# A change to a kernel

A Trainium2 kernel in raw Bass. Each change is traced through the code before it is run; then its result is given, and at the end why.

## The inputs

From the reference program:

~~~python
D_MODEL = 1024
BATCH = 1
SEQ = 1024
DEPTH = 1
CHUNK = 64
BLOCK = 128
N_META = 16
FRONT = BLOCK
META_START = FRONT - N_META
N_MIXERS = 3
SB_DIM = 128
SB_HEADS = D_MODEL // SB_DIM
DIFF_DIM = 128
DIFF_HEADS = D_MODEL // (2 * DIFF_DIM)
SWA_DIM = 64
SWA_Q_HEADS = D_MODEL // SWA_DIM
SWA_KV_HEADS = SWA_Q_HEADS // 8
SWA_GROUP = SWA_Q_HEADS // SWA_KV_HEADS
WINDOW = 128
WINDOW_CHUNKS = WINDOW // CHUNK
D_FF = 2816
ROPE_THETA = 10000.0
RMS_EPS = 1e-5
NEG = -1e30
HI = lax.Precision.HIGHEST
kernel_name = "hybrid_stickbreak_diff_swa_macaron"
_drawn_inputs = setup_inputs
def setup_inputs(seed: int = 0) -> dict:
    key = jax.random.key(seed)
    ks = jax.random.split(key, 19)
    n_sb = len(range(0, DEPTH, N_MIXERS))
    n_diff = len(range(1, DEPTH, N_MIXERS))
    n_swa = len(range(2, DEPTH, N_MIXERS))
    def normal(k, shape, scale):
        return scale * jax.random.normal(k, shape, jnp.float32)
    def gain(k, shape):
        return 1.0 + 0.02 * jax.random.normal(k, shape, jnp.float32)
    swa_cols = (SWA_Q_HEADS + 2 * SWA_KV_HEADS) * SWA_DIM
    return {
        "x": normal(ks[0], (BATCH, SEQ, D_MODEL), 1.0),
        "meta_tokens": normal(ks[1], (N_META, D_MODEL), 1.0),
        "ffn1_norm": gain(ks[2], (DEPTH, D_MODEL)),
        "ffn1_w_in": normal(ks[3], (DEPTH, D_MODEL, 2 * D_FF), D_MODEL ** -0.5),
        "ffn1_w_out": normal(ks[4], (DEPTH, D_FF, D_MODEL), D_FF ** -0.5),
        "mix_norm": gain(ks[5], (DEPTH, D_MODEL)),
        "ffn2_norm": gain(ks[6], (DEPTH, D_MODEL)),
        "ffn2_w_in": normal(ks[7], (DEPTH, D_MODEL, 2 * D_FF), D_MODEL ** -0.5),
        "ffn2_w_out": normal(ks[8], (DEPTH, D_FF, D_MODEL), D_FF ** -0.5),
        "sb_w_qkv": normal(ks[9], (n_sb, D_MODEL, 3 * SB_HEADS * SB_DIM), D_MODEL ** -0.5),
        "sb_w_o": normal(ks[10], (n_sb, SB_HEADS * SB_DIM, D_MODEL), D_MODEL ** -0.5),
        "diff_w_qkv": normal(ks[11], (n_diff, D_MODEL, 3 * DIFF_HEADS * 2 * DIFF_DIM), D_MODEL ** -0.5),
        "diff_lambda": normal(ks[12], (n_diff, 4, DIFF_DIM), 0.1),
        "diff_subln": gain(ks[13], (n_diff, 2 * DIFF_DIM)),
        "diff_w_o": normal(ks[14], (n_diff, DIFF_HEADS * 2 * DIFF_DIM, D_MODEL), D_MODEL ** -0.5),
        "swa_w_qkv": normal(ks[15], (n_swa, D_MODEL, swa_cols), D_MODEL ** -0.5),
        "swa_sinks": normal(ks[16], (n_swa, SWA_Q_HEADS), 0.5),
        "swa_w_o": normal(ks[17], (n_swa, SWA_Q_HEADS * SWA_DIM, D_MODEL), D_MODEL ** -0.5),
        "final_norm": gain(ks[18], (D_MODEL,)),
    }
def setup_inputs(seed=0):
    import zlib
    import numpy as np
    out = dict(_drawn_inputs(seed))
    spreads = {}
    factors = {'meta_tokens': 3.045,
     'ffn1_norm': 6.193,
     'mix_norm': 4.176,
     'ffn2_norm': 8.0,
     'final_norm': 2.901}
    for name, (base, spread) in spreads.items():
        noise = np.random.default_rng([zlib.crc32(name.encode()), seed]).standard_normal(out[name].shape)
        drawn = base * np.exp(spread * noise) if base else spread * noise
        out[name] = __import__('jax').numpy.asarray(drawn.astype(out[name].dtype))
    for name, factor in factors.items():
        out[name] = (out[name] * factor).astype(out[name].dtype)
    return out
~~~

## The kernel

This version passes the check below. Parts that the changes do not touch are left out, as marked.

~~~python
from contextlib import ExitStack
import concourse.bass as bass
from concourse import mybir
F32 = mybir.dt.float32
F32R = mybir.dt.float32r
ALU = mybir.AluOpType
ACT = mybir.ActivationFunctionType
P = 128
BANK = 512
FRAMES, META, D_MODEL = 1024, 16, 1024
TOKENS = FRAMES + META
KT = D_MODEL // P
D_FF = 2816
FF_TILES = D_FF // P
HK = KT // 2
HEADS = 8
# ... lines 17 to 21 left out
FFN1, QKV, FFN2 = range(3)
HALF = (TOKENS // 2, TOKENS // 2, FRAMES // 2)
UNIT_CHUNKS = (2, 2, 1)
BLOCKS = (FF_TILES, 3 * HEADS // 2, FF_TILES)
UNITS = tuple(blocks - 1 for blocks in BLOCKS)
PRODUCTS = 7
# ... lines 28 to 34 left out
REGION_OF = ((0, 1, 2, 3, 4, 5, 6, 3), (0, 6, 4, 2, 1, 5, 3, 2), (0, 1, 3, 4, 2, 5, 6, 4))
# ... lines 36 to 48 left out
META_TILE = FRAMES // P
HIDDEN_PAIRS = 10
GROUPS = HIDDEN_PAIRS // 2
DOWN_UNITS = GROUPS * HK
DOWN_ORDER = (0, 1, 3, 2, 4, 5, 6)
DOWN_FREE = (1, 1, 2, 2, 3, 6, 7)
MADE_ALL, HI_ALL, LO_ALL, LO_POOL_ALL = 4 * HIDDEN_PAIRS, 7 * HIDDEN_PAIRS, 4 * HIDDEN_PAIRS, 3 * HIDDEN_PAIRS
SUMS_CLEARED = 3
TAKEN_ALL = SUMS_CLEARED + PRODUCTS * DOWN_UNITS
SUMS_ALL = 1 + 3 * HK
# ... lines 59 to 65 left out
S = len(STEPS)
# ... lines 67 to 77 left out
    at, end = t0 * P, min(t1 * P, TOKENS)
# ... lines 79 to 115 left out
def build(nc, x, meta, gains_in, w1_in, w1_out, w2_in, w2_out, w_qkv, w_o, g_final, out):
    ctx = ExitStack()
    with ctx:
# ... lines 119 to 129 left out
        scratch = sbuf("scratch", [P, 8320], F32)
# ... lines 131 to 138 left out
        psum = ctx.enter_context(nc.psum_tensor("psum", [P, 8, BANK], F32))
        hidden_dram = nc.dram_tensor("hidden", (2 * P, TOKENS), F32).ap()
        pairs_dram = nc.dram_tensor("pairs", (PRODUCTS * PAIR_ROWS, TOKENS), F32).ap()
        qkv_dram = nc.dram_tensor("qkv", (3 * HEADS * P, META + TOKENS), F32).ap()[:, META:]
        def piece(arena, at, *dims):
            size = 1
            for n in dims:
                size *= n
            flat = arena[:, at:at + size]
            if len(dims) == 2:
                return flat.rearrange("p (a b) -> p a b", a=dims[0])
            if len(dims) == 3:
                return flat.rearrange("p (a b c) -> p a b c", a=dims[0], b=dims[1])
            if len(dims) == 4:
                return flat.rearrange("p (a b c d) -> p a b c d", a=dims[0], b=dims[1], c=dims[2])
            return flat
# ... lines 155 to 160 left out
        def part(n, name, k):
            if name in ("B11", "T1"):
                return flat(n, scratch[:, 5672 + k * HALF[n]:5672 + (k + 1) * HALF[n]])
            v, low = {"B21": (1, 0), "B12": (1, 1), "T3": (1, 1), "B22": (5, 0), "T2": (5, 0), "T4": (5, 1)}[name]
            at = (low * HK + k) * HALF[n]
# ... lines 166 to 182 stand in the diff
        raw_v = piece(scratch, 3592, TOKENS)
        raw_k = piece(scratch, 5672, TOKENS)
        raw_q = piece(scratch, 6712, FRAMES)
        raw_wo = [piece(scratch, at, HEADS, P) for at in (5672, 6712)]
        out_tiles = piece(scratch, 0, 4, D_MODEL)
        gain_row = piece(scratch, 4096, D_MODEL)
        square_out = piece(scratch, 6144, 2, BANK)
# ... lines 190 to 206 left out
        wd = {n: piece(region(REGION_OF[n][4]), 0, 2, 2, D_MODEL) for n in (FFN1, FFN2)}
        hid = {n: [piece(region(REGION_OF[n][5]), at, 2, TOKENS) for at in (0, 2 * TOKENS)] for n in (FFN1, FFN2)}
# ... lines 209 to 227 left out
        squared, summed, root_taken, rstd = sem("squared"), sem("summed"), sem("root_taken"), sem("rstd")
        norms = [{name: sem(f"norm{n}_{name}") for name in ("un", "hi", "lo", "lo_pool")} for n in range(3)]
        ffns = [{name: sem(f"ffn{n}_{name}") for name in
                 ("p_loaded", "p_hi", "p_lo", "p_used", "p_gate", "p_up", "w_loaded", "mixed", "w_hi", "w_lo", "used", "x_copied", "y", "w", "c22", "c21", "c12",
                  "silu0", "stored") + (("silu1", "hid0", "hid1", "d_loaded", "h_loaded", "d_hi", "h_hi",
                                         "d_lo", "h_lo", "down", "added") if n != QKV else ())}
                for n in range(3)]
        made, pair_hi, pair_lo, pair_lo_pool = sem("made"), sem("pair_hi"), sem("pair_lo"), sem("pair_lo_pool")
        stored_first, stored_second = sem("stored_first"), sem("stored_second")
        stored_high, stored_last = sem("stored_high"), sem("stored_last")
        taken, sums_added = sem("taken"), sem("sums_added")
# ... lines 239 to 270 left out
        def _(sp_eng):
# ... lines 272 to 282 left out
            def load_first(n):
                sp_eng.wait_ge(ffns[n]["p_lo"], 4)
                for i, src in enumerate(weight_blocks(n, 1)):
                    sp_eng.dma_start(raw_gu[:, i], src).then_inc(ffns[n]["w_loaded"], 16)
            def load_weights(n, u):
# ... lines 288 to 290 left out
                sp_eng.dma_start(raw_gu[:, 0], gate).then_inc(s["w_loaded"], 16)
                sp_eng.wait_ge(s["w_lo"], PRODUCTS * u - 2)
                sp_eng.dma_start(raw_gu[:, 1], up).then_inc(s["w_loaded"], 16)
            def store_plain(n):
# ... lines 295 to 300 left out
                for done, count, tile, begin, src in parts_of:
                    rows = (qkv_dram if n == QKV else hidden_dram)[tile * P:(tile + 1) * P, begin:begin + half]
                    sp_eng.wait_ge(s[done], count)
                    sp_eng.dma_start(rows, src[:, 0:half]).then_inc(s["stored"], 16)
            def store_last(n):
                s, half = ffns[n], HALF[n]
                sp_eng.wait_ge(s["hid0"], UNITS[n])
                sp_eng.dma_start(hidden_dram[P:2 * P, 0:half], u0[:, 0:half]).then_inc(s["stored"], 16)
                sp_eng.wait_ge(s["hid1"], UNITS[n])
                sp_eng.dma_start(hidden_dram[P:2 * P, half:2 * half], c22[:, 0:half]).then_inc(s["stored"], 16)
            def store_part(n, name, pair, low, src, ready, count, stored):
                half, v = HALF[n], PART_OF.index(name)
                rows = pairs_dram[bass.ds(pair * P + v * PAIR_ROWS, P), low * half:(low + 1) * half]
                sp_eng.wait_ge(ready, count)
                sp_eng.dma_start(rows, src[:, 0:half]).then_inc(stored, 16)
            def store_first(n, pair):
                hi, lo = HI_ALL * (n // 2) + 7 * pair, LO_ALL * (n // 2) + 4 * pair
                store_part(n, "B11", pair, 0, x1, pair_hi, hi + 1, stored_first)
# ... lines 319 to 334 stand in the diff
                store_part(n, "T3", pair, 1, r1, pair_lo_pool, lo + 1, stored_last)
                store_part(n, "T2", pair, 1, r0, pair_lo_pool, lo + 2, stored_last)
                store_part(n, "T4", pair, 1, x3, pair_lo_pool, lo + 3, stored_last)
            def pairs_stored(n, pairs):
                all_of = HIDDEN_PAIRS * (n // 2) + pairs
                sp_eng.wait_ge(stored_second, 64 * all_of)
                sp_eng.wait_ge(stored_high, 32 * all_of)
                sp_eng.wait_ge(stored_last, 64 * all_of)
            def store_qkv(u):
                s, half = ffns[QKV], HALF[QKV]
                for done, tile, begin, src in (("silu0", 0, half, g0), ("c22", BLOCKS[QKV], 0, g1),
# ... lines 346 to 348 left out
                    sp_eng.dma_start(rows, src[:, 0:half]).then_inc(s["stored"], 16)
            def load_down_weights(n, u, group, d, j):
                w_out = (w1_out, None, w2_out)[n]
                for far in range(2):
                    src = w_out[bass.ds(group * (4 * P) + P, 4 * P), (d + HK * far) * P:(d + HK * far + 1) * P]
                    sp_eng.dma_start(raw_b[j][:, far], src.rearrange("(k p) d -> p k d", p=P))\
                        .then_inc(ffns[n]["w_loaded"], 16)
# ... lines 356 to 361 left out
            def load_down(n):
                s, w_out = ffns[n], (w1_out, None, w2_out)[n]
                for i, tile in enumerate((0, FF_TILES - 1)):
                    sp_eng.dma_start(raw_d[:, i], w_out[tile * P:(tile + 1) * P, :]).then_inc(s["d_loaded"], 16)
            def load_hidden(n):
                s = ffns[n]
                rows = hidden_dram[:, 0:2 * HALF[n]].rearrange("(t p) d -> p t d", p=P)
                sp_eng.dma_start(raw_h[:, :, 0:2 * HALF[n]], rows).then_inc(s["h_loaded"], 16)
            def ffn(n):
                s, first_down = ffns[n], PRODUCTS * UNITS[n]
                load_first(n)
                store_plain(n)
                load_weights(n, 1)
                with sp_eng.Fori(0, HIDDEN_PAIRS - 1) as i:
                    load_weights(n, 2 * i + 2)
# ... lines 377 to 383 stand in the diff
                def room_free(products):
                    sp_eng.wait_ge(s["used"], PRODUCTS * (UNITS[n] - 1) + products)
                sp_eng.wait_ge(s["w_lo"], PRODUCTS * (UNITS[n] - 1) + 5)
                sp_eng.wait_ge(s["mixed"], 4 * UNITS[n])
# ... lines 388 to 402 stand in the diff
                load_pairs(n, 0, 0, (6,))
                store_last(n)
                pairs_stored(n, HIDDEN_PAIRS)
                def next_weights(u, group, d):
                    sp_eng.wait_ge(s["w_lo"], first_down + PRODUCTS * (u + 1))
                    sp_eng.wait_ge(s["w_loaded"], 32 * UNITS[n] + 32 * (u + 2))
                    load_down_weights(n, u + 2, group + (d + 2) // HK, (d + 2) % HK, d % 2)
                with sp_eng.Fori(0, GROUPS // 2) as i:
                    for room in range(2):
                        group = 2 * i + room
                        sp_eng.wait_ge(s["used"], first_down + PRODUCTS * HK * group)
                        for d, places in enumerate(((0, 1), (2, 3), (4, 5), (6,))):
                            next_weights(HK * group + d, group, d)
                            load_pairs(n, group + 1, 1 - room, places)
                u = DOWN_UNITS - HK
                next_weights(u, GROUPS - 1, 0)
# ... lines 419 to 425 stand in the diff
            sp_eng.dma_start(gains[:], gains_in[:, :, :]).then_inc(gains_loaded, 16)
            for t in range(1, META_TILE + 1):
                load_x(t)
            load_plain(FFN1)
            ffn(FFN1)
            def load_k(hd):
                rows_of = qkv_dram[bass.ds((hd + HEADS) * P, P), :]
# ... lines 433 to 440 left out
            def load_v(hd):
                rows_of = qkv_dram[bass.ds((hd + 2 * HEADS) * P, P), :]
# ... lines 443 to 459 left out
            sp_eng.wait_ge(ffns[QKV]["stored"], 64 * UNITS[QKV])
# ... lines 461 to 463 left out
            sp_eng.wait_ge(ffns[QKV]["stored"], 64 * BLOCKS[QKV])
# ... lines 465 to 474 left out
            sp_eng.wait_ge(sums_added, 2 * SUMS_ALL)
# ... lines 476 to 489 left out
        def _(pool):
# ... lines 491 to 505 left out
            def plain_weights(n):
                for i, (half, up) in enumerate(PLAIN_SLOT):
                    slot = ring[:, PLAIN_SLOT[half, up]]
                    pool.wait_ge(ffns[n]["p_hi"], i + 1)
                    nc.gpsimd.tensor_tensor(slot[:, 1], (a11, a12, a21, a22)[2 * half + up],
                                            slot[:, 0].bitcast(F32), ALU.subtract).then_inc(ffns[n]["p_lo"], 1)
            def rows_lo(n, v):
                for k in range(HK):
                    ins = inputs(n, v)
                    pool.wait_ge(norms[n]["hi"], hi_count(v, k))
# ... lines 516 to 518 left out
            def units(n):
# ... lines 520 to 525 left out
                pool.wait_ge(s["w_loaded"], 32)
# ... lines 527 to 540 left out
                mix(s2, a12, s2, ALU.subtract)
                weight_lo(n, 5, 5)
                weight_lo(n, 3, 6)
                for at, v in enumerate((0, 6, 1, 2, 4, 5)):
# ... lines 545 to 553 stand in the diff
                else:
                    with pool.Fori(0, HIDDEN_PAIRS - 1) as i:
# ... lines 556 to 564 stand in the diff
                    nc.gpsimd.tensor_tensor(raw[:, 0:half].bitcast(F32R), raw[:, 0:half], high[:, 0:half], ALU.subtract)\
                        .then_inc(pair_lo_pool, 1)
            def last_weight_lo(n, v, count):
                slot = ring[:, SLOT_OF[v]]
                pool.wait_ge(ffns[n]["w_hi"], PRODUCTS * (UNITS[n] - 1) + count)
                nc.gpsimd.tensor_tensor(slot[:, 1], {3: s3, 6: s2}[v], slot[:, 0].bitcast(F32), ALU.subtract)\
                    .then_inc(ffns[n]["w_lo"], 1)
            def down(n):
                s, half = ffns[n], HALF[n]
                def weights_lo(u, j):
                    for k, v in enumerate(DOWN_ORDER):
                        slot = slot_b(j, k)
                        pool.wait_ge(s["w_hi"], PRODUCTS * (u + UNITS[n]) + k + 1)
# ... lines 578 to 585 stand in the diff
                        weights_lo(HK * group + d + 1, (d + 1) % 2)
# ... lines 587 to 600 stand in the diff
                cols = slice(part * half, (part + 1) * half)
                pool.wait_ge(done, 2 * hd + part + 1)
                nc.gpsimd.tensor_tensor(dst[:, 1, cols], src[:, cols], dst[:, 0, cols].bitcast(F32), ALU.subtract)\
                    .then_inc(lo, 1)
            def split_wo(dt):
                pool.wait_ge(wo_hi, dt + 1)
                nc.gpsimd.tensor_tensor(wo[dt][:, 1], raw_wo[dt % 2], wo[dt][:, 0].bitcast(F32), ALU.subtract)\
                    .then_inc(wo_lo, 1)
            def head(hd, j, last=False):
                for s in range(S):
                    at, n = step_cols(s)
                    row = row_part(s, at, n)
                    behind = row_part(s, at + 1, n)
                    pool.wait_ge(left, S * hd + s + 1)
                    if first_step(s):
                        key = row[:, 0:1]
                        nc.gpsimd.tensor_tensor(key, key, key, ALU.subtract)
                        row, behind = row[:, 1:], behind[:, 1:]
                    else:
                        pool.wait_ge(weights, S * hd + s)
                    nc.gpsimd.tensor_tensor(row, row, behind, ALU.subtract).then_inc(weights, 1)
# ... lines 622 to 632 left out
            pool.wait_ge(ffns[QKV]["w_lo"], PRODUCTS * UNITS[QKV])
            nc.gpsimd.memset(scratch[:, 0:21 * P], 0.0).then_inc(const_set, 1)
# ... lines 635 to 644 left out
        def _(act):
# ... lines 646 to 653 left out
            def split_rows(n, v):
                for k in range(HK):
# ... lines 656 to 660 left out
                    elif v == 1:
                        act.wait_ge(norms[n]["un"], STEPS_TO["T4"] + k + 1)
                    elif v == 5:
                        lo_made(act, n, 1, k)
                    nc.scalar.activation(flat(n, inputs(n, v)[:, 0, k]), part(n, PART_OF[v], k), ACT.Copy)\
                        .then_inc(norms[n]["hi"], 1)
            def norm_halves(n, tile_ready, orders=(range(KT), range(KT))):
# ... lines 668 to 674 stand in the diff
                    sums = banks(n, NORM_BANKS[n][c])
                    nc.scalar.activation(sums, sums, ACT.Sqrt, scale=1.0 / D_MODEL, bias=eps[:, 0:1])\
                        .then_inc(root_taken, 1)
# ... lines 678 to 691 stand in the diff
                    if n == FFN1 and c == 0:
                        plain_weights(n)
                    if n == FFN1 and c == 1:
                        split_rows(n, 0)
                    root(c)
                split_rows(n, 4)
                if n == FFN1:
# ... lines 699 to 702 left out
            def early_weights(n):
                act.wait_ge(ffns[n]["w_loaded"], 32)
                weight_hi(n, 0)
                weight_hi(n, 4)
            def plain_weights(n):
# ... lines 708 to 710 left out
                elif n == QKV:
                    act.wait_ge(ffns[FFN1]["used"], PRODUCTS * (UNITS[FFN1] + DOWN_UNITS))
# ... lines 713 to 716 left out
            def units(n):
# ... lines 718 to 721 left out
                def copy_x(u):
                    product_over(u, 0)
                    wait(act, s["c12"], u)
                    nc.scalar.activation(flat(n, xy[:, 0:half]), target(n, "a"), ACT.Copy).then_inc(s["x_copied"], 1)
                def pair_high(src, dst, ready, count):
                    act.wait_ge(ready, count)
                    nc.scalar.activation(dst[:, 0:half].bitcast(F32R), src[:, 0:half], ACT.Copy).then_inc(pair_hi, 1)
# ... lines 729 to 747 left out
                def first_out(u, pair=None):
                    product_over(u, 4)
                    if ffn:
                        if pair is not None:
                            act.wait_ge(stored_high, 32 * (HIDDEN_PAIRS * (n // 2) + pair + 1))
                            act.wait_ge(pair_lo_pool, LO_POOL_ALL * (n // 2) + 3 * pair + 2)
                        nc.scalar.activation(flat(n, g0[:, 0:half]), target(n, "a"), ACT.Silu).then_inc(s["silu0"], 1)
                    else:
                        act.wait_ge(s["stored"], 64 * u + 64)
                        nc.scalar.activation(flat(n, g0[:, 0:half])[:, ::-1, ::-1], target(n, "a"), ACT.Copy)\
                            .then_inc(s["silu0"], 1)
                def silu_second(u):
                    act.wait_ge(s["c12"], u + 1)
                    nc.scalar.activation(g1[:, 0:half], g1[:, 0:half], ACT.Silu).then_inc(s["silu1"], 1)
# ... lines 762 to 772 left out
                def first_unit():
# ... lines 774 to 788 left out
                    act.wait_ge(s["w_loaded"], 64)
# ... lines 790 to 800 left out
                def unit(u, last):
# ... lines 802 to 804 left out
                    if not last:
                        act.wait_ge(s["w_loaded"], 32 * u + 64)
# ... lines 807 to 816 left out
                def ffn_unit(u, second, pair, last=False):
# ... lines 818 to 826 left out
                    if not last:
                        act.wait_ge(s["w_loaded"], 32 * u + 64)
# ... lines 829 to 860 left out
            def weights_high(n, u, j, places=range(PRODUCTS)):
                s = ffns[n]
                for k in places:
                    v = DOWN_ORDER[k]
                    act.wait_ge(s["w_loaded"], 32 * (u + UNITS[n] + 1))
                    if v in (1, 3, 2):
                        act.wait_ge(s["mixed"], 4 * (u + UNITS[n]) + 3)
                    elif v == 6:
                        act.wait_ge(s["mixed"], 4 * (u + UNITS[n]) + 4)
                    act.wait_ge(s["used"], PRODUCTS * (u + UNITS[n] - 1) + DOWN_FREE[k])
                    nc.scalar.activation(slot_b(j, k)[:, 0], sources_b(j)[v], ACT.Copy).then_inc(s["w_hi"], 1)
            def down(n):
# ... lines 873 to 884 left out
                nc.scalar.activation(wd[n][:, 0], raw_d, ACT.Copy).then_inc(s["d_hi"], 1)
# ... lines 886 to 889 left out
            def h_ready(c, kt):
                done = KT * (2 * c + 1)
                act.wait_ge(ffns[FFN1]["added"], done + kt + 1)
            norm_halves(QKV, h_ready)
            units(QKV)
            def split(name, part, hd, j):
                dst, src, half, loaded, count, hi = ((k[j], raw_k, TOKENS // 2, k_loaded, 32, k_hi) if name == "k" else
# ... lines 897 to 899 left out
                nc.scalar.activation(dst[:, 0, cols], src[:, cols], ACT.Copy).then_inc(hi, 1)
# ... lines 901 to 961 left out
            act.wait_ge(ffns[QKV]["used"], PRODUCTS * (UNITS[QKV] - 1) + 1)
# ... lines 963 to 974 left out
            def h_ready_2(c, kt):
                act.wait_ge(o_added, O_ORDER.index((1 - c, kt)) + 1)
# ... lines 977 to 979 left out
            def square_out_of(t, half):
# ... lines 981 to 983 left out
                nc.scalar.activation(square_out[:, m % 2, :], psum[:, out_bank(t, half), :], ACT.Square,
                                     accum_out=stats[:, t, half:half + 1]).then_inc(out_squared, 1)
            def root_out_of(t):
# ... lines 987 to 993 stand in the diff
                square_out_of(t, 1)
                root_out_of(t)
            for t in range(4, OUT_TILES):
# ... lines 997 to 1003 left out
        def _(dve):
# ... lines 1005 to 1031 left out
            def rows_lo(n, v):
                for k in range(HK):
# ... lines 1034 to 1036 left out
                    dve.wait_ge(norms[n]["hi"], hi_count(v, k))
# ... lines 1038 to 1065 left out
            def add_share(n, chunks, c, dt):
                (at, cols), m = chunks[c], c * KT + dt
                dve.wait_ge(ffns[n]["down"], m + 1)
                nc.vector.scalar_tensor_tensor(out=h[:, dt, at:at + cols], in0=psum[:, 4 + m % 4, 0:cols],
                                               scalar=0.5, in1=h[:, dt, at:at + cols],
                                               op0=ALU.mult, op1=ALU.add).then_inc(ffns[n]["added"], 1)
            def units(n):
                s, half = ffns[n], HALF[n]
                ffn, last_unit = n != QKV, UNITS[n] - 1
                def add(out, in0, bank, done, reverse=False):
# ... lines 1076 to 1078 left out
                    nc.vector.tensor_tensor(dst, flat(n, in0[:, 0:half]), target(n, bank), ALU.add).then_inc(s[done], 1)
# ... lines 1080 to 1083 left out
                def unit(u, last):
# ... lines 1085 to 1087 left out
                    dve.wait_ge(s["stored"], 64 * (u + 1))
# ... lines 1089 to 1100 left out
                    dve.wait_ge(s["c22"], u + 1)
                    add(c22, xy, "c", "c12", reverse=True)
                def mix_first(u):
                    dve.wait_ge(s["w_loaded"], 32 * u + 64)
# ... lines 1105 to 1116 left out
                def difference(out, in0, in1):
                    nc.vector.tensor_tensor(out[:, 0:half], in0[:, 0:half], in1[:, 0:half], ALU.subtract).then_inc(made, 1)
# ... lines 1119 to 1121 left out
                def first_tile(u, pair):
# ... lines 1123 to 1126 left out
                    dve.wait_ge(pair_hi, 7 * pairs_to(pair) + 1)
                    low(u0, u0, x1)
                def first_difference_low(pair):
                    dve.wait_ge(pair_hi, 7 * pairs_to(pair) + 2)
                    low(x3, r0, x2)
                def second_tile(u, pair):
# ... lines 1133 to 1137 left out
                    dve.wait_ge(pair_hi, 7 * pairs_to(pair) + 4)
# ... lines 1139 to 1143 left out
                def ffn_unit(u, second=False, pair=None, last=False):
# ... lines 1145 to 1152 left out
                    elif pair is None:
                        dve.wait_ge(s["stored"], 32)
                    else:
                        dve.wait_ge(stored_second, 64 * pairs_to(pair + 1))
                    dve.wait_ge(s["y"], u + 1)
                    product_over(u, 3)
                    add(c22, xy, "d", "w")
# ... lines 1160 to 1165 stand in the diff
                    product_over(u, 5)
                    if second:
                        dve.wait_ge(stored_first, 64 * pairs_to(pair + 1))
                    add(u0, xy, "d", "c21")
                    dve.wait_ge(s["silu0"], u + 1)
                    dve.wait_ge(s["c21"], u + 1)
                    nc.vector.tensor_tensor(u0[:, 0:half], g0[:, 0:half], u0[:, 0:half], ALU.mult).then_inc(s["hid0"], 1)
# ... lines 1173 to 1179 left out
                    if pair is not None and not second:
                        dve.wait_ge(stored_high, 32 * pairs_to(pair + 1))
                        dve.wait_ge(pair_lo_pool, 3 * pairs_to(pair) + 1)
                    add(g1, xy, "c", "c12")
# ... lines 1184 to 1191 stand in the diff
                    else:
                        out = r1
                        if pair is not None:
                            dve.wait_ge(stored_last, 64 * pairs_to(pair + 1))
                    nc.vector.tensor_tensor(out[:, 0:half], g1[:, 0:half], c22[:, 0:half], ALU.mult)\
# ... lines 1197 to 1200 left out
                def clear(out, done):
                    nc.vector.memset(out[:, 0:half], 0.0).then_inc(done, 1)
# ... lines 1203 to 1214 left out
            def mix_down(n, u, j):
                s, at = ffns[n], 4 * (u + UNITS[n])
                a11, _, a21, _, _, a22, _ = sources_b(j)
                dve.wait_ge(s["w_loaded"], 32 * (u + UNITS[n] + 1))
                dve.wait_ge(s["w_lo"], PRODUCTS * (u + UNITS[n] - 1) + (6 if isinstance(u, int) and u == 0 else 3))
                nc.vector.tensor_tensor(s3_b, a11, a21, ALU.subtract).then_inc(s["mixed"], 1)
                dve.wait_ge(s["mixed"], at + 1)
                nc.vector.tensor_tensor(a21, a21, a22, ALU.add).then_inc(s["mixed"], 1)
                dve.wait_ge(s["mixed"], at + 2)
                nc.vector.tensor_tensor(s2_b, a21, a11, ALU.subtract).then_inc(s["mixed"], 1)
            def mix_down_last(n, u, j):
                s, a12 = ffns[n], sources_b(j)[4]
# ... lines 1227 to 1237 stand in the diff
                    if behind is not None:
                        dve.wait_ge(taken, front + behind)
                    nc.vector.scalar_tensor_tensor(out=flat(n, dst), in0=target(n, bank), scalar=0.5, in1=flat(n, dst),
                                                   op0=ALU.mult, op1=ALU.add).then_inc(taken, 1)
                if d == 2:
                    dve.wait_ge(sums_added, SUMS_ALL * (n // 2) + 1)
                take(0, common, "a", behind=0)
# ... lines 1245 to 1274 stand in the diff
                t0, t1 = VT_ROUNDS[r]
                whole = min(t1, META_TILE)
                dve.wait_ge(v_hi, V_PARTS * hd + r + 2)
                src = psum[:, VT_BANK, 0:(whole - t0) * P].rearrange("p (t d) -> p t d", d=P)
                nc.vector.tensor_tensor(v[:, 1, t0:whole, :], src, v[:, 0, t0:whole, :].bitcast(F32), ALU.subtract)\
                    .then_inc(v_lo, 1)
                if t1 > META_TILE:
                    at = (META_TILE - t0) * P
                    nc.vector.tensor_tensor(v[0:META, 1, META_TILE, :], psum[0:META, VT_BANK, at:at + P],
                                            v[0:META, 0, META_TILE, :].bitcast(F32), ALU.subtract).then_inc(v_lo, 1)
# ... lines 1285 to 1292 left out
            def mix_lo(place, hd):
# ... lines 1294 to 1296 left out
                if isinstance(hd, int):
                    dst, src, hi = o[:, 1, hd, cols], psum[:, bank, 0:2 * P], o[:, 0, hd, cols]
                else:
                    dst, hi = (o[:, part, bass.ds(hd, 1), cols] for part in (1, 0))
                    src = psum[:, bank:bank + 1, 0:2 * P]
                nc.vector.tensor_tensor(dst, src, hi.bitcast(F32), ALU.subtract).then_inc(o_lo, 1)
# ... lines 1303 to 1308 left out
            def head(hd, first=False):
                for s in range(S):
# ... lines 1311 to 1329 left out
                    nc.vector.tensor_tensor_scan(row_part(s, at + 1, n), bank, zero[:, 0:1].to_broadcast([P, n]),
                                                 begin, ALU.mult, ALU.add).then_inc(left, 1)
# ... lines 1332 to 1351 left out
            dve.wait_ge(ffns[QKV]["used"], PRODUCTS * UNITS[QKV])
# ... lines 1353 to 1379 left out
            def scale_rows(t):
# ... lines 1381 to 1387 left out
                for half in range(2):
                    cols = slice(half * BANK, (half + 1) * BANK)
                    nc.vector.scalar_tensor_tensor(out=out_tiles[:, t % 4, cols], in0=psum[:, out_bank(t, half), :],
                                                   scalar=stats[:, t, 3:4], in1=gain_row[:, cols],
                                                   op0=ALU.mult, op1=ALU.mult).then_inc(out_scaled, 1)
            def last_turn():
# ... lines 1394 to 1403 stand in the diff
                        scale_rows(SCALE_AT[q])
                total(3)
                scale_rows(3)
# ... lines 1407 to 1413 left out
        def _(pe):
# ... lines 1415 to 1431 left out
            def sums(n, c, ats=range(KT)):
                bank = NORM_BANKS[n][c]
                for at in ats:
                    m = c * KT + at
                    pe.wait_ge(squared, 2 * KT * n + m + 1)
                    half, parts_of = HALF[n], UNIT_CHUNKS[n]
# ... lines 1438 to 1444 stand in the diff
                s = ffns[n]
                cols = HALF[n] // UNIT_CHUNKS[n]
                def multiply(v, kts):
# ... lines 1448 to 1476 left out
                def first_unit():
                    for v in MADE:
# ... lines 1479 to 1487 left out
                        else:
                            pe.wait_ge(s["c22"], 1)
# ... lines 1490 to 1492 left out
                def unit(u):
                    pe.wait_ge(s["w_lo"], PRODUCTS * u)
                    pe.wait_ge(s["silu0"], u)
# ... lines 1496 to 1509 left out
                    if isinstance(u, int) and u == UNITS[n] - 1:
                        pe.wait_ge(s["w_lo"], PRODUCTS * UNITS[n])
                    else:
                        pe.wait_ge(s["w_lo"], PRODUCTS * u + 8)
                    pe.wait_ge(s["c22"], u + 1)
# ... lines 1515 to 1520 left out
            def down_unit(n, u, group, room, d):
                s, front = ffns[n], TAKEN_ALL * (n // 2) + PRODUCTS * u
                cols = HALF[n] // UNIT_CHUNKS[n]
                for k, v in enumerate(DOWN_ORDER):
                    slot, ins = slot_b(d % 2, k), room_b(n, room, k)
                    if d == 0:
                        pe.wait_ge(landed[k], 16 * (GROUPS * (n // 2) + group + 2))
                    pe.wait_ge(s["w_lo"], PRODUCTS * (u + UNITS[n]) + k + 1)
                    if v != 1:
                        pe.wait_ge(taken, front + {0: 1, 3: 2, 2: 3, 4: 4, 5: 6, 6: 7}[v])
                    for c in range(UNIT_CHUNKS[n]):
                        dst = psum[:, UNIT_BANKS[n][TARGETS[v]] + c, 0:cols]
                        at = slice(c * cols, (c + 1) * cols)
                        for i in range(2):
                            last = product(dst, (slot[:, 0, i], slot[:, 1, i]), (ins[:, i, 0, at], ins[:, i, 1, at]),
# ... lines 1536 to 1541 stand in the diff
                            down_unit(n, 2 * HK * i + (HK * room + d), 2 * i + room, room, d)
                for d in range(HK):
# ... lines 1544 to 1551 stand in the diff
                for ft in range(2):
                    last = product(psum[:, bank, 0:cols], (wd[n][:, 0, ft, d], wd[n][:, 1, ft, d]),
                                   (hid[n][0][:, ft, at:at + cols], hid[n][1][:, ft, at:at + cols]),
                                   start=ft == 0, stop=ft == 1)
# ... lines 1556 to 1586 left out
            def last_turn():
                for q in range(2 * KT):
                    wait(pe, ffns[FFN2]["added"], q - 3)
# ... lines 1590 to 1637 left out
            def transpose_v(r, hd, first=False):
# ... lines 1639 to 1642 left out
                for tile in range(t0, t1):
                    rows_of = META if tile == META_TILE else P
# ... lines 1645 to 1680 left out
            pe.wait_ge(ffns[QKV]["silu0"], UNITS[QKV])
            pe.wait_ge(ffns[QKV]["c12"], UNITS[QKV])
# ... lines 1683 to 1717 left out
~~~

## The check

Each version is built for the chip and then run in the instruction-level simulator with its race detector on. The run must end, and the outputs must be finite and agree with the reference within bounds. A version can fail by a data race, a semaphore race, a deadlock, NaN or inf, wrong values, a read of memory that it has not written, or a refusal by the build. The simulator fills memory that was never written with NaN and refuses most reads of bytes that still belong to an earlier tile. The race detector takes semaphore waits and drains, with what follows from them, as order. Queue order serves between TensorE's matmuls and transposes, except in the row-tile case below; on another engine it does not order a compute instruction's write after an earlier compute instruction's read, whatever the distance. It also counts as data races, when nothing orders them, two engines on one PSUM bank and 32-partition quadrant, reads included; two matmuls from different row tiles of one tiling mode into one bank and quadrant; and two Pool instructions in which different Q7 cores both read or both write the same 16 partitions, the cores being counted from each operand's start partition. A wait on an engine's compute instruction covers its earlier compute instructions. Most reads of SBUF or PSUM bytes last written under another tensor's name are refused, padding included.

## Change 1, to the kernel above

~~~diff
--- before.py
+++ after.py
@@ -166,17 +166,17 @@
             return flat(n, plain_regions[REGION_OF[n][v]][:, at:at + HALF[n]])
         def target(n, name):
             return banks(n, UNIT_BANKS[n][name])
-        sq_half = [piece(scratch, 4112, 2, HALF[n]) for n in range(3)]
         raw_gu = piece(scratch, 0, 2, KT, P)
         a11, a12 = raw_gu[:, 0, 0:HK], raw_gu[:, 0, HK:KT]
         a21, a22 = raw_gu[:, 1, 0:HK], raw_gu[:, 1, HK:KT]
         s3 = piece(scratch, 2048, HK, P)
         s2 = piece(scratch, 2560, HK, P)
         xy, c22, g0, g1, u0 = (scratch[:, 3072 + 520 * j:3072 + 520 * (j + 1)] for j in range(5))
-        x1, x2, x3, r0, r1 = (scratch[:, 5672 + 520 * j:5672 + 520 * (j + 1)] for j in range(5))
+        sq_half = [(c22, u0) if n == QKV else (g0, g1) for n in range(3)]
+        x1, x3, r0, r1, x2 = (scratch[:, 5672 + 520 * j:5672 + 520 * (j + 1)] for j in range(5))
         raw_b = [piece(scratch, 1024 * j, 2, 4, P) for j in range(2)]
         s3_b, s2_b, s4_b = (piece(scratch, 2048 + 256 * j, 2, P) for j in range(3))
-        sums_b = (xy, g0, g1, u0)
+        sums_b = (xy, g0, g1, x2)
         raw_d = piece(scratch, 5672, 2, D_MODEL)
         raw_h = piece(scratch, 5672, 2, TOKENS)
         rows = [scratch[:, at:at + tiles * P] for at, tiles in zip(ROW_AT, ROW_TILES)]
@@ -319,16 +319,17 @@
                 store_part(n, "B11", pair, 1, u0, pair_lo, lo + 1, stored_first)
                 store_part(n, "T1", pair, 0, x2, pair_hi, hi + 2, stored_first)
                 store_part(n, "T1", pair, 1, x3, pair_lo, lo + 2, stored_first)
-            def store_second(n, pair):
+            def store_second(n, pair, last=False):
                 hi, lo = HI_ALL * (n // 2) + 7 * pair, LO_ALL * (n // 2) + 4 * pair
                 store_part(n, "B21", pair, 0, x1, pair_hi, hi + 3, stored_second)
                 store_part(n, "B22", pair, 0, x2, pair_hi, hi + 4, stored_second)
+                store_part(n, "T3", pair, 0, g1, pair_hi, hi + 5, stored_high)
+                store_part(n, "T2", pair, 0, g0, pair_hi, hi + 6, stored_high)
+                if last:
+                    sp_eng.wait_ge(ffns[n]["w_loaded"], 32 * UNITS[n] + 32)
+                    load_down_weights(n, 1, 0, 1, 1)
                 store_part(n, "B22", pair, 1, c22, pair_lo, lo + 3, stored_second)
                 store_part(n, "B21", pair, 1, u0, pair_lo, lo + 4, stored_second)
-            def store_high(n, pair):
-                hi = HI_ALL * (n // 2) + 7 * pair
-                store_part(n, "T3", pair, 0, g1, pair_hi, hi + 5, stored_high)
-                store_part(n, "T2", pair, 0, g0, pair_hi, hi + 6, stored_high)
             def store_rest(n, pair):
                 hi, lo = HI_ALL * (n // 2) + 7 * pair, LO_POOL_ALL * (n // 2) + 3 * pair
                 store_part(n, "T4", pair, 0, x1, pair_hi, hi + 7, stored_last)
@@ -377,7 +378,6 @@
                     store_first(n, i)
                     load_weights(n, 2 * i + 3)
                     store_second(n, i)
-                    store_high(n, i)
                     store_rest(n, i)
                 load_weights(n, UNITS[n] - 1)
                 store_first(n, HIDDEN_PAIRS - 1)
@@ -388,15 +388,12 @@
                 load_down_weights(n, 0, 0, 0, 0)
                 pairs_stored(n, HIDDEN_PAIRS - 1)
                 sp_eng.wait_ge(stored_first, 64 * HIDDEN_PAIRS * (n // 2 + 1))
-                store_second(n, HIDDEN_PAIRS - 1)
+                store_second(n, HIDDEN_PAIRS - 1, last=True)
                 room_free(1)
                 load_pairs(n, 0, 0, (0, 1))
-                store_high(n, HIDDEN_PAIRS - 1)
                 room_free(2)
                 load_pairs(n, 0, 0, (2, 3))
                 store_rest(n, HIDDEN_PAIRS - 1)
-                sp_eng.wait_ge(s["w_loaded"], 32 * UNITS[n] + 32)
-                load_down_weights(n, 1, 0, 1, 1)
                 room_free(3)
                 load_pairs(n, 0, 0, (4, 5))
                 room_free(4)
@@ -419,7 +416,7 @@
                 sp_eng.wait_ge(s["stored"], 64)
                 load_hidden(n)
                 next_weights(u + 1, GROUPS - 1, 1)
-                sp_eng.wait_ge(s["h_lo"], 1)
+                sp_eng.wait_ge(s["h_lo"], 4)
                 load_down(n)
                 sp_eng.wait_ge(s["w_lo"], first_down + PRODUCTS * DOWN_UNITS)
             load_x(0)
@@ -545,9 +542,9 @@
                     weight_lo(n, v, 7 + at)
                 def unit(u, pair=None):
                     for at, v in enumerate((3, 0, 6, 1, 2, 4, 5)):
-                        if at == 2 and pair is not None:
-                            pair_rows_lo(n, pair)
                         weight_lo(n, v, PRODUCTS * u + 6 + at)
+                        if pair is not None and at in (0, 2):
+                            pair_rows_lo(n, pair, (0, 1) if at == 0 else (2,))
                 if n == QKV:
                     with pool.Fori(1, UNITS[n] - 1) as u:
                         unit(u)
@@ -556,9 +553,10 @@
                         unit(2 * i + 1)
                         unit(2 * i + 2, i)
                     unit(UNITS[n] - 2)
-            def pair_rows_lo(n, pair):
+            def pair_rows_lo(n, pair, which=range(3)):
                 half, hi = HALF[n], HI_ALL * (n // 2) + 7 * pair
-                for at, (raw, high) in enumerate(((r1, g1), (r0, g0), (x3, x1))):
+                for at in which:
+                    raw, high = ((r1, g1), (r0, g0), (x3, x1))[at]
                     if at == 1:
                         pool.wait_ge(made, MADE_ALL * (n // 2) + 4 * pair + 4)
                     pool.wait_ge(pair_hi, hi + 5 + at)
@@ -578,8 +576,9 @@
                         nc.gpsimd.tensor_tensor(slot[:, 1], sources_b(j)[v], slot[:, 0].bitcast(F32), ALU.subtract)\
                             .then_inc(s["w_lo"], 1)
                 last_weight_lo(n, 3, 6)
-                pair_rows_lo(n, HIDDEN_PAIRS - 1)
+                pair_rows_lo(n, HIDDEN_PAIRS - 1, (0, 1))
                 last_weight_lo(n, 6, 7)
+                pair_rows_lo(n, HIDDEN_PAIRS - 1, (2,))
                 weights_lo(0, 0)
                 with pool.Fori(0, GROUPS - 1) as group:
                     for d in range(HK):
@@ -587,14 +586,19 @@
                 u = DOWN_UNITS - HK
                 weights_lo(u + 1, 1)
                 pool.wait_ge(s["h_hi"], 1)
-                nc.gpsimd.tensor_tensor(hid[n][1][:, :, 0:2 * half], raw_h[:, :, 0:2 * half],
-                                        hid[n][0][:, :, 0:2 * half].bitcast(F32), ALU.subtract)\
-                    .then_inc(s["h_lo"], 1)
+                for ft in range(2):
+                    for late in range(2):
+                        at = slice(late * half, (late + 1) * half)
+                        nc.gpsimd.tensor_tensor(hid[n][1][:, ft, at], raw_h[:, ft, at],
+                                                hid[n][0][:, ft, at].bitcast(F32), ALU.subtract).then_inc(s["h_lo"], 1)
                 weights_lo(u + 2, 0)
                 weights_lo(u + 3, 1)
                 pool.wait_ge(s["d_hi"], 1)
-                nc.gpsimd.tensor_tensor(wd[n][:, 1], raw_d, wd[n][:, 0].bitcast(F32), ALU.subtract)\
-                    .then_inc(s["d_lo"], 1)
+                for ft in range(2):
+                    for far in range(2):
+                        at = slice(far * HK * P, (far + 1) * HK * P)
+                        nc.gpsimd.tensor_tensor(wd[n][:, 1, ft, at], raw_d[:, ft, at],
+                                                wd[n][:, 0, ft, at].bitcast(F32), ALU.subtract).then_inc(s["d_lo"], 1)
             def split(name, part, hd, j):
                 dst, src, half, done, lo = ((k[j], raw_k, TOKENS // 2, k_hi, k_lo) if name == "k" else
                                             (q[j], raw_q, FRAMES // 2, q_hi, q_lo))
@@ -668,7 +672,7 @@
                 half = HALF[n]
                 def square(c, kt, m):
                     wait(act, summed, 2 * KT * n + m - 1)
-                    nc.scalar.activation(sq_half[n][:, m % 2], h[:, kt, c * half:(c + 1) * half], ACT.Square)\
+                    nc.scalar.activation(sq_half[n][m % 2][:, 0:half], h[:, kt, c * half:(c + 1) * half], ACT.Square)\
                         .then_inc(squared, 1)
                 def root(c):
                     act.wait_ge(summed, KT * (2 * n + c + 1))
@@ -678,14 +682,13 @@
                 nc.scalar.preload_act_table(ACT.Sqrt)
                 if n == QKV:
                     plain_weights(n)
-                    early_weights(n)
                 for c in range(2):
                     for at, kt in enumerate(orders[c]):
                         if n == FFN2 and KT * c + at == RING_FREE + 1:
                             plain_weights(n)
                         if (n, c, at) in ((QKV, 1, KT - 2), (FFN2, 1, HK)):
                             split_rows(n, 0)
-                        if (n, c, at) == (FFN2, 1, KT - 2):
+                        if (n, c, at) in ((QKV, 1, 0), (FFN2, 1, KT - 2)):
                             early_weights(n)
                         tile_ready(c, kt)
                         square(c, kt, KT * c + at)
@@ -987,7 +990,7 @@
                 act.wait_ge(out_total, t + 1)
                 nc.scalar.activation(stats[:, t, 3:4], stats[:, t, 2:3], ACT.Sqrt, scale=1.0 / D_MODEL,
                                      bias=eps[:, 0:1]).then_inc(out_root, 1)
-            act.wait_ge(ffns[FFN2]["d_lo"], 1)
+            act.wait_ge(ffns[FFN2]["d_lo"], 4)
             nc.scalar.preload_act_table(ACT.Sqrt)
             for t in range(4):
                 square_out_of(t, 0)
@@ -1160,6 +1163,7 @@
                     dve.wait_ge(s["w"], u + 1)
                     add(c22, c22, "c", "c22")
                     if last:
+                        clear(sums_b[3], taken)
                         mix_down(n, 0, 0)
                     else:
                         mix_first(u)
@@ -1184,8 +1188,6 @@
                     if last:
                         dve.wait_ge(s["c12"], u + 1)
                         clear(sums_b[0], taken)
-                        dve.wait_ge(s["stored"], 48)
-                        clear(sums_b[3], taken)
                     dve.wait_ge(s["silu1"], u + 1)
                     if second or last:
                         out = c22
@@ -1227,11 +1229,28 @@
                 dve.wait_ge(s["mixed"], 4 * (u + UNITS[n]) + 3)
                 dve.wait_ge(s["w_lo"], PRODUCTS * (u + UNITS[n]))
                 nc.vector.tensor_tensor(s4_b, a12, s2_b, ALU.subtract).then_inc(s["mixed"], 1)
-            def down_unit(n, u, d, final=False, more=True):
+            def quarter(n, d, far, late):
+                return h[:, d + HK * far, late * HALF[n]:(late + 1) * HALF[n]]
+            def add_common(n, d, quarters):
+                dve.wait_ge(taken, TAKEN_ALL * (n // 2) + SUMS_CLEARED + PRODUCTS * (DOWN_UNITS - HK + d + 1))
+                for far, late in quarters:
+                    rows_of = quarter(n, d, far, late)
+                    nc.vector.tensor_tensor(rows_of, sums_b[d][:, 0:HALF[n]], rows_of, ALU.add).then_inc(sums_added, 1)
+            def common_among(n, at):
+                if at in (1, 3):
+                    add_common(n, 2 + at // 2, [(1, 0)])
+                elif at in (8, 10, 12, 14) if n == FFN1 else at in (4, 5, 6, 7):
+                    i = at // 2 - 4 if n == FFN1 else at - 4
+                    add_common(n, 2 + i // 2, [(i % 2, 1)])
+            def common_before(n, at):
+                front = SUMS_ALL * (n // 2) + 1
+                if at == 6:
+                    dve.wait_ge(sums_added, front + 8)
+                elif at == (16 if n == FFN1 else 8):
+                    dve.wait_ge(sums_added, front + 12)
+            def down_unit(n, u, d, more=True):
                 s, half = ffns[n], HALF[n]
                 front = TAKEN_ALL * (n // 2) + SUMS_CLEARED + PRODUCTS * u
-                quarter = {(far, late): h[:, d + HK * far, late * half:(late + 1) * half]
-                           for far in range(2) for late in range(2)}
                 common = sums_b[d][:, 0:half]
                 def take(place, dst, bank, behind=None):
                     dve.wait_ge(s["used"], PRODUCTS * (u + UNITS[n]) + place + 1)
@@ -1245,30 +1264,29 @@
                 take(1, common, "b", behind=1)
                 if more:
                     mix_down(n, u + 1, (d + 1) % 2)
-                take(2, quarter[1, 1], "d")
-                take(3, quarter[1, 1], "c", behind=3)
+                take(2, quarter(n, d, 1, 1), "d")
+                take(3, quarter(n, d, 1, 1), "c", behind=3)
                 if more:
                     mix_down_last(n, u + 1, (d + 1) % 2)
-                take(4, quarter[0, 0], "a")
-                take(5, quarter[1, 0], "d")
-                take(6, quarter[0, 1], "c")
-                if final:
-                    dve.wait_ge(taken, front + PRODUCTS)
-                    for at in ((1, 1), (1, 0), (0, 1)):
-                        nc.vector.tensor_tensor(quarter[at], common, quarter[at], ALU.add).then_inc(sums_added, 1)
+                take(4, quarter(n, d, 0, 0), "a")
+                take(5, quarter(n, d, 1, 0), "d")
+                take(6, quarter(n, d, 0, 1), "c")
             def down(n, chunks):
                 with dve.Fori(0, GROUPS - 1) as group:
                     for d in range(HK):
                         down_unit(n, HK * group + d, d)
                 for d in range(HK):
-                    down_unit(n, DOWN_UNITS - HK + d, d, final=True, more=d < HK - 1)
-                dve.wait_ge(sums_added, SUMS_ALL * (n // 2 + 1))
+                    down_unit(n, DOWN_UNITS - HK + d, d, more=d < HK - 1)
+                    if d in (1, 2):
+                        add_common(n, d - 1, ((1, 1), (1, 0), (0, 1)))
                 if n == FFN1:
                     for c in range(len(chunks)):
                         if c == 3:
                             reciprocal(QKV, 0)
                         for dt in range(KT):
+                            common_before(n, KT * c + dt)
                             add_share(n, chunks, c, dt)
+                            common_among(n, KT * c + dt)
                             if c == 3 and dt == HK:
                                 rows(QKV, "B11")
             def take_v(r, hd):
@@ -1394,10 +1412,12 @@
                 s = ffns[FFN2]
                 for q in range(2 * KT):
                     at, dt = q // KT * BANK, q % KT
+                    common_before(FFN2, q)
                     dve.wait_ge(s["down"], q + 1)
                     nc.vector.scalar_tensor_tensor(out=h[:, dt, at:at + BANK], in0=psum[:, 4 + dt % 4, :],
                                                    scalar=0.5, in1=h[:, dt, at:at + BANK],
                                                    op0=ALU.mult, op1=ALU.add).then_inc(s["added"], 1)
+                    common_among(FFN2, q)
                     if q in TOTAL_AT:
                         total(TOTAL_AT[q])
                     if q in SCALE_AT:
@@ -1438,7 +1458,7 @@
                     cols = half // parts_of
                     for j in range(parts_of):
                         last = nc.tensor.matmul(psum[:, bank + j, 0:cols], ones[:],
-                                                sq_half[n][:, m % 2, j * cols:(j + 1) * cols],
+                                                sq_half[n][m % 2][:, j * cols:(j + 1) * cols],
                                                 start=at == 0, stop=at == KT - 1)
                     last.then_inc(summed, 1)
             def units(n):
@@ -1536,6 +1556,7 @@
                                            start=v < 4 and i == 0, stop=v in (1, 4, 5, 6) and i == 1)
                     last.then_inc(s["used"], 1)
             def down_units(n):
+                pe.wait_ge(ffns[n]["silu0"], UNITS[n])
                 with pe.Fori(0, GROUPS // 2) as i:
                     for room in range(2):
                         for d in range(HK):
@@ -1544,8 +1565,8 @@
                     down_unit(n, DOWN_UNITS - HK + d, GROUPS - 1, 0, d)
             def plain_turn_begins(n):
                 s = ffns[n]
-                pe.wait_ge(s["h_lo"], 1)
-                pe.wait_ge(s["d_lo"], 1)
+                pe.wait_ge(s["h_lo"], 4)
+                pe.wait_ge(s["d_lo"], 4)
                 pe.wait_ge(taken, TAKEN_ALL * (n // 2 + 1) - 1)
             def plain_group(n, dt, bank, at, cols):
                 d = slice(dt * P, (dt + 1) * P)
~~~

### Trace

1. Hunks in order.
- Scratch: `sq_half` becomes `(c22, u0)` for QKV and `(g0, g1)` otherwise. `x1, x3, r0, r1, x2` are permuted. `sums_b[3]` moves from `u0` to `x2`.
- SP: `store_high` is folded into `store_second`. The last call also loads down weights 1. `h_lo` is awaited at 4.
- Pool: pair rows are split (0,1) and (2). The `h_lo` and `d_lo` work becomes four instructions each.
- Act: the square operands change, QKV `early_weights` moves to (1,0), and `d_lo` is awaited at 4.
- DVE: the `x2` clear comes earlier. Common adds are deferred into the plain turn, with `common_before` waits.
- PE: square operands, a new `silu0` wait, and `h_lo`/`d_lo` at 4.

2. Addresses. xy is at 3072, c22 3592, g0 4112, g1 4632, u0 5152, x1 5672, x3 6192, r0 6712, r1 7232 and x2 7752 to 8272, inside 8320. `raw_h` covers 5672 to 7752 and `raw_d` 5672 to 7720, so both stop at or before x2. `part` B11/T1 ends at 7752 at most. The sum in x2 survives all three.

3. QKV squares. With g0 and g1 still holding sums until `at` 14, squares must avoid them; c22 and u0 do. Could the store DMAs still be reading these? `load_hidden` follows `wait_ge(s["stored"], 64)`, and the plain products depend on its data. The first QKV square waits on `added` 9, which comes after them. Later DVE writes in QKV units follow the roots, which wait for all `summed`. In FFN2 the second buffer moves from 4624 to 4632 and ends at 5144, inside g1. The `ROW_AT` values are left out. Shapes are [P, half] on both sides.

4. SP's last unit. Is `raw_b[1]` (1024 to 2048) free? SP has already waited `w_lo` 7*(UNITS-1)+5, the last Pool read of a blocks: `unit(UNITS-2)` ends at 7*(UNITS-2)+12, the same number. It also waited `mixed` 4*UNITS. Only s3 and s2 remain to be read, above 2048. The wait for `w_loaded` 32*UNITS+32 depends only on the load already issued. Free.

5. SP now waits for `pair_hi` +5 and +6 before the low B22/B21 stores, while DVE waits `stored_second` 64*(pair+1) before `add(c22, xy, "d", "w")`. Could Act's highs 5 and 6 sit behind that add? Act's `ffn_unit` order is left out. The printed `first_out` needs `stored_high` before writing g0, after product 4, so the highs precede that point. No printed line makes them depend on "w". This remains open but has no demonstrated cycle.

6. Pool in unit u=2i+2: v=3 (count 7u+6), rows 0 and 1, v=0 (7u+7), v=6 (7u+8), row 2. Formerly the rows stood before v=6 as well, so only v=0 is newly behind them. SP's second load for unit 2i+3 waits 7(2i+3)-2 = 7(2i+2)+5, which the preceding Pool unit delivers; that does not depend on v=0. PE unit u needs 7u+8, after rows 0 and 1 in both orders. `first_out` needs pool count +2 and DVE needs +1, both now earlier. Row 2 after v=6 relaxes the chain for v=6, but row 2 itself now stands behind v=6 and its `w_hi` wait.

7. Clear of x2 after `c22`. Are earlier x2 accesses ordered? For pair 9, `stored_second` 64*pairs covers the high store, which follows Act's write. It also covers the low c22 store, which follows DVE's low read of x2. The printed branch awaits it before `w`, ahead of the clear. The old `stored` 48 belonged to u0, which is no longer cleared.

8. PE reads `taken` with a front lacking the three clears. At u=0, v=0 (bank a) needs 1, v=3 (d) needs 2, v=2 (c) needs 3. The first clear is now x2, before Act reads bank a. The suspicion is a PSUM race on a. `pe.wait_ge(ffns[n]["silu0"], UNITS[n])` closes it: 21 units give 21 increments. For d: the other two taken-clears are xy, after `c12`, and g0, whose data is read by `hid0` after `c21`. Whichever is second, the d read is finished. The third comes after both, so c is read too. v=4 needs 4, the first take, as before.

9. Counts of `sums_added`: one clear, 3 for d=0, 3 for d=1, one each at `at` 1 and 3, then four. That is 13 = SUMS_ALL. `common_before` at 6 waits for front+8: 6+2 exist. At 8 or 16 it waits for front+12: all twelve exist. No wait precedes its increments.

10. DVE order on h. For q=4 and 5, h rows 4 and 5 got their early common before down units 2 and 3 ended. Inside the next down unit, `behind=1` waits for a take issued after those adds, and this covers them. q=3 touches quarter (0,0) of d=3, take 4 of the last unit. Waiting `down` implies PE's `taken` at TAKEN_ALL*(n//2+1)-1, so takes up to place 5 are complete. Take 6 writes (0,1), first used by `add_common(3)` after its full `taken` wait of 3+7*20=143. Rows 6 and 7 in the first half are added at 1 and 3, before the wait at 6.

11. Late quarters. FFN2 adds them at q 4 to 7, and q=8 starts columns 512 on. FFN1 adds them at 8, 10, 12, 14. The `chunks` value is left out, but `h_ready` uses KT*(2c+1), two chunks to a half, so at 16 starts the second half. Act's c=0 squares read columns 0 to 520 while these adds write 520 to 1040: disjoint. Its c=1 squares need `added` above 24.

12. Reuse of sums. `gain_row` (4096 to 5120) overlays g0 and g1. SP still has `wait_ge(sums_added, 2 * SUMS_ALL)`, 26, reached at q=7. Scaling needs complete columns, hence q 7 or later, so no circle appears. xy under out tile 3 is covered by the wait at q=8.

13. Split low parts. `raw_h[:, ft, at]` and `hid` slices have width half; `raw_d` slices are 512 wide, four covering [2,1024]. All Pool operands are SBUF. Printed waits on `h_lo` and `d_lo` all rise to 4: SP, Act, PE. `square_out`, under `raw_d`, follows Act's wait for 4.

14. `early_weights` for QKV at (1,0) waits only `w_loaded` 32, and the DVE adds feeding the squares need no w_hi. No cycle is visible.

15. Weighing: the riskiest new access is PE's first down product into bank a, closed by the added `silu0` wait. Next are the deferred adds to h, closed by `common_before` and the take chain. The residue is Act's hidden order in step 5. The printed lines support a forecast of passing.

Verdict before the run: it passes the check (chance of passing: 80 in 100).

### Result

The version passed the check. It also gave the right result on a Trainium2 chip.

## Why change 1 passed

A near version failed with a data race:

~~~text
RaceCondition: Single-core race (core 0)
WRITE(scratch) without proper synchronization with prior op READ(scratch) which is DVE instruction #623, but this WRITE is only synchronized with DVE instructions through #621.
Prior Instruction I-5804 : DVE TensorTensor wait:S[taken]>=136 out=[dt.float32@h_set+6760:[[8320, 128], [1, 520]]] in=[dt.float32@scratch_set+4632:[[8320, 128], [1, 520]], dt.float32@h_set+6760:[[8320, 128], [1, 520]]] op=AluOpType.add  update:S[sums_added]++1
[cut]
~~~

From that version to this one:

~~~diff
--- before.py
+++ after.py
@@ -167,5 +167,4 @@
         def target(n, name):
             return banks(n, UNIT_BANKS[n][name])
-        sq_half = [piece(scratch, 4112, 2, HALF[n]) for n in range(3)]
         raw_gu = piece(scratch, 0, 2, KT, P)
         a11, a12 = raw_gu[:, 0, 0:HK], raw_gu[:, 0, HK:KT]
@@ -174,4 +173,5 @@
         s2 = piece(scratch, 2560, HK, P)
         xy, c22, g0, g1, u0 = (scratch[:, 3072 + 520 * j:3072 + 520 * (j + 1)] for j in range(5))
+        sq_half = [(c22, u0) if n == QKV else (g0, g1) for n in range(3)]
         x1, x3, r0, r1, x2 = (scratch[:, 5672 + 520 * j:5672 + 520 * (j + 1)] for j in range(5))
         raw_b = [piece(scratch, 1024 * j, 2, 4, P) for j in range(2)]
@@ -673,5 +673,5 @@
                 def square(c, kt, m):
                     wait(act, summed, 2 * KT * n + m - 1)
-                    nc.scalar.activation(sq_half[n][:, m % 2], h[:, kt, c * half:(c + 1) * half], ACT.Square)\
+                    nc.scalar.activation(sq_half[n][m % 2][:, 0:half], h[:, kt, c * half:(c + 1) * half], ACT.Square)\
                         .then_inc(squared, 1)
                 def root(c):
@@ -1459,5 +1459,5 @@
                     for j in range(parts_of):
                         last = nc.tensor.matmul(psum[:, bank + j, 0:cols], ones[:],
-                                                sq_half[n][:, m % 2, j * cols:(j + 1) * cols],
+                                                sq_half[n][m % 2][:, j * cols:(j + 1) * cols],
                                                 start=at == 0, stop=at == KT - 1)
                     last.then_inc(summed, 1)
~~~

The easiest place to break is g1. It is `sums_b[2]`, and the deferred `common_among` still reads it for FFN1 at `at` 8 and 10, when QKV's norm squares may already have begun. The line that keeps it right is `sq_half = [(c22, u0) if n == QKV else (g0, g1) for n in range(3)]`.

The near version kept `piece(scratch, 4112, 2, HALF[n])`. Its second half starts at 4112 + 520 = 4632, which is g1. The read in the message is `scratch_set+4632` with `h_set+6760`. Since 6760 = 6*1040 + 520, this is tile 6, late half. Its `taken` wait is 3 + 7*(16 + 2 + 1) = 136. That is `at` 10.

The write is likely ScalarE's square for m = 1, because the message does not show it. `h_ready` gives it `added` >= 8 + 1 + 1 = 10, the share at 9. The share and the common add at 10 follow, which matches #621 against #623.

The rule comes from the message: a write by one engine needs synchronization with another engine's prior read of the same bytes. The kernel before the change used the same scratch safely. There, `final=True` issued every common add before the turn, and `dve.wait_ge(sums_added, SUMS_ALL * (n // 2 + 1))` stood before the shares.

The trace in hindsight. The forecast was right. Step 3 decided it: it moved the squares off the live sums.

One claim in step 3 is false: "With g0 and g1 still holding sums until `at` 14". g0 is `sums_b[1]`, whose last add is issued after the third final down unit, before the turn. g1 is last read at `at` 10. The adds at 12 and 14 read x2. Only g1 was therefore exposed, as the near run shows.

The recounts of 143, 13 and 26 hold, and so does the `taken` threshold of `TAKEN_ALL*(n//2+1)-1`, which is 142 for FFN1.

Steps 5 and 14 left orders open behind left-out ScalarE lines, and step 8 took the g0 clear from left-out lines. The pass settles for the checker that no cycle or race arises there.

To carry over. When reads of a shared scratch buffer are deferred past a point where another engine starts the next phase, list every buffer that phase writes and compare its wait count with the last deferred read of the same columns.
